# Feed-forward weight groups whose low half is finished by an accumulating DMA: matmul order on the tensor engine and the placement of the negated copy on the scalar engine

A Trainium2 kernel in raw Bass, reviewed for correctness before it was run.

## The reference

~~~python
import jax, jax.numpy as jnp
from jax import lax
import numpy as np
D_MODEL = 2048
BATCH = 1
SEQ = 256
DEPTH = 1
D_FF = 5632
CONV_WIDTH = 1024
CONV_K = 3
N_HEADS = 16
N_KV = 4
GROUP = N_HEADS // N_KV
HEAD_DIM = 64
ATTN_WIDTH = N_HEADS * HEAD_DIM
MIX_WIDTH = CONV_WIDTH + ATTN_WIDTH
KV_WIDTH = N_KV * HEAD_DIM
CMP_BLOCK = 32
CMP_STRIDE = 16
CMP_HIDDEN = 256
SLC_BLOCK = 64
SLC_TOPK = 16
N_LOCAL = 2
WINDOW = 512
Q_BLOCK = 128
N_GATES = 3
ROPE_THETA = 10000.0
EPS = 1e-6
NEG = -1e30
FORCE = 1e9
IN_WIDTH = 3 * CONV_WIDTH + ATTN_WIDTH + 6 * KV_WIDTH + N_GATES * N_HEADS
kernel_name = "hybrid_conv_nsa_macaron"
def rmsnorm(x, g):
    xf = x.astype(jnp.float32)
    y = xf * lax.rsqrt(jnp.mean(xf * xf, axis=-1, keepdims=True) + EPS)
    return (y * g.astype(jnp.float32)).astype(x.dtype)
def swiglu(h, wg, wu, wd):
    return (jax.nn.silu(h @ wg) * (h @ wu)) @ wd
def rope_tables(s):
    pos = jnp.arange(s, dtype=jnp.float32)
    inv = ROPE_THETA ** (-jnp.arange(0, HEAD_DIM, 2, dtype=jnp.float32) / HEAD_DIM)
    ang = pos[:, None] * inv[None, :]
    return jnp.cos(ang), jnp.sin(ang)
def apply_rope(x, cos, sin):
    x1, x2 = jnp.split(x, 2, axis=-1)
    c = cos[None, :, None, :]
    s = sin[None, :, None, :]
    return jnp.concatenate([x1 * c - x2 * s, x2 * c + x1 * s], axis=-1).astype(x.dtype)
def masked_softmax(s, mask):
    s = jnp.where(mask, s.astype(jnp.float32), NEG)
    return jax.nn.softmax(s, axis=-1) * mask
def short_conv_mixer(h, b_gate, c_gate, conv_w):
    u = c_gate * h
    y = lax.conv_general_dilated(
        u, conv_w[:, None, :].astype(u.dtype), window_strides=(1,),
        padding=[(CONV_K - 1, 0)], dimension_numbers=("NWC", "WIO", "NWC"),
        feature_group_count=CONV_WIDTH)
    return b_gate * y
def compress(tok, w1, w2, pe):
    s = tok.shape[1]
    n_cmp = (s - CMP_BLOCK) // CMP_STRIDE + 1
    idx = jnp.arange(n_cmp)[:, None] * CMP_STRIDE + jnp.arange(CMP_BLOCK)[None, :]
    blocks = tok[:, idx] + pe[None, None, :, None, :]
    hid = jax.nn.gelu(jnp.einsum('bnlhd,ldf->bnhf', blocks, w1))
    return jnp.einsum('bnhf,fd->bnhd', hid, w2)
def nsa_attention(q, kc, vc, ks, vs, kw, vw, gates):
    bsz, s = q.shape[0], q.shape[1]
    n_cmp = kc.shape[1]
    n_slc = s // SLC_BLOCK
    top_k = min(SLC_TOPK, n_slc)
    n_qb = s // Q_BLOCK
    q = (q * (HEAD_DIM ** -0.5)).reshape(bsz, s, N_KV, GROUP, HEAD_DIM)
    gates = gates.reshape(bsz, s, N_KV, GROUP, N_GATES)
    cmp_start = jnp.arange(n_cmp) * CMP_STRIDE
    cmp_end = cmp_start + CMP_BLOCK - 1
    slc_start = jnp.arange(n_slc) * SLC_BLOCK
    overlap = jnp.clip(jnp.minimum(cmp_start[:, None] + CMP_BLOCK, slc_start[None, :] + SLC_BLOCK)
                       - jnp.maximum(cmp_start[:, None], slc_start[None, :]), 0, None)
    overlap = overlap.astype(jnp.float32) / CMP_BLOCK
    ks_blk = ks.reshape(bsz, n_slc, SLC_BLOCK, N_KV, HEAD_DIM).transpose(0, 3, 1, 2, 4)
    vs_blk = vs.reshape(bsz, n_slc, SLC_BLOCK, N_KV, HEAD_DIM).transpose(0, 3, 1, 2, 4)
    kw_pad = jnp.pad(kw, ((0, 0), (WINDOW, 0), (0, 0), (0, 0)))
    vw_pad = jnp.pad(vw, ((0, 0), (WINDOW, 0), (0, 0), (0, 0)))
    bi = jnp.arange(bsz)[:, None, None, None]
    hi = jnp.arange(N_KV)[None, None, :, None]
    jblk = jnp.arange(n_slc)
    def block(c):
        s0 = c * Q_BLOCK
        qc = lax.dynamic_slice_in_dim(q, s0, Q_BLOCK, axis=1)
        gc = lax.dynamic_slice_in_dim(gates, s0, Q_BLOCK, axis=1)
        t = s0 + jnp.arange(Q_BLOCK)
        sc = jnp.einsum('bqhgd,bnhd->bqhgn', qc, kc)
        mc = (cmp_end[None, :] <= t[:, None])[None, :, None, None, :]
        pc = masked_softmax(sc, mc)
        o_cmp = jnp.einsum('bqhgn,bnhd->bqhgd', pc.astype(vc.dtype), vc)
        imp = jnp.einsum('bqhgn,nj->bqhj', pc, overlap)
        tb = t // SLC_BLOCK
        forced = (jblk[None, :] == 0) | ((jblk[None, :] <= tb[:, None])
                                         & (jblk[None, :] > tb[:, None] - N_LOCAL))
        valid = slc_start[None, :] <= t[:, None]
        imp = jnp.where(forced[None, :, None, :], FORCE, imp)
        imp = jnp.where(valid[None, :, None, :], imp, NEG)
        top_val, top_idx = lax.top_k(imp, top_k)
        sel_ok = top_val > 0.5 * NEG
        k_sel = ks_blk[bi, hi, top_idx]
        v_sel = vs_blk[bi, hi, top_idx]
        k_sel = k_sel.reshape(bsz, Q_BLOCK, N_KV, top_k * SLC_BLOCK, HEAD_DIM)
        v_sel = v_sel.reshape(bsz, Q_BLOCK, N_KV, top_k * SLC_BLOCK, HEAD_DIM)
        pos = top_idx[..., None] * SLC_BLOCK + jnp.arange(SLC_BLOCK)
        ms = sel_ok[..., None] & (pos <= t[None, :, None, None, None])
        ms = ms.reshape(bsz, Q_BLOCK, N_KV, 1, top_k * SLC_BLOCK)
        ss = jnp.einsum('bqhgd,bqhmd->bqhgm', qc, k_sel)
        ps = masked_softmax(ss, ms)
        o_slc = jnp.einsum('bqhgm,bqhmd->bqhgd', ps.astype(v_sel.dtype), v_sel)
        kwc = lax.dynamic_slice_in_dim(kw_pad, s0, Q_BLOCK + WINDOW, axis=1)
        vwc = lax.dynamic_slice_in_dim(vw_pad, s0, Q_BLOCK + WINDOW, axis=1)
        p = s0 - WINDOW + jnp.arange(Q_BLOCK + WINDOW)
        dist = t[:, None] - p[None, :]
        mw = ((dist >= 0) & (dist < WINDOW) & (p >= 0)[None, :])[None, :, None, None, :]
        sw = jnp.einsum('bqhgd,bkhd->bqhgk', qc, kwc)
        pw = masked_softmax(sw, mw)
        o_win = jnp.einsum('bqhgk,bkhd->bqhgd', pw.astype(vwc.dtype), vwc)
        o = gc[..., 0:1] * o_cmp + gc[..., 1:2] * o_slc + gc[..., 2:3] * o_win
        return o.reshape(bsz, Q_BLOCK, ATTN_WIDTH)
    out = lax.map(block, jnp.arange(n_qb))
    return out.transpose(1, 0, 2, 3).reshape(bsz, s, ATTN_WIDTH)
def hybrid_mixer(h, w_in, conv_w, cmp_k_w1, cmp_k_w2, cmp_k_pe, cmp_v_w1, cmp_v_w2,
                 cmp_v_pe, conv_out_norm, attn_out_norm, w_out, cos, sin):
    bsz, s, _ = h.shape
    proj = h @ w_in
    sizes = [CONV_WIDTH, CONV_WIDTH, CONV_WIDTH, ATTN_WIDTH] + [KV_WIDTH] * 6
    cuts = list(np.cumsum(sizes))
    (c_h, c_b, c_c, q, k_c, v_c, k_s, v_s, k_w, v_w, g) = jnp.split(proj, cuts, axis=-1)
    y_conv = short_conv_mixer(c_h, c_b, c_c, conv_w)
    hd = lambda a, n: a.reshape(bsz, s, n, HEAD_DIM)
    q = apply_rope(hd(q, N_HEADS), cos, sin)
    k_c = apply_rope(hd(k_c, N_KV), cos, sin)
    k_s = apply_rope(hd(k_s, N_KV), cos, sin)
    k_w = apply_rope(hd(k_w, N_KV), cos, sin)
    kc = compress(k_c, cmp_k_w1, cmp_k_w2, cmp_k_pe)
    vc = compress(hd(v_c, N_KV), cmp_v_w1, cmp_v_w2, cmp_v_pe)
    gates = jax.nn.sigmoid(g).reshape(bsz, s, N_HEADS, N_GATES)
    y_attn = nsa_attention(q, kc, vc, k_s, hd(v_s, N_KV), k_w, hd(v_w, N_KV), gates)
    y = jnp.concatenate([rmsnorm(y_conv, conv_out_norm), rmsnorm(y_attn, attn_out_norm)], axis=-1)
    return y @ w_out
def setup_inputs(seed: int = 0) -> dict:
    key = jax.random.key(seed)
    ks = jax.random.split(key, 24)
    f32 = jnp.float32
    nrm = lambda k, shape, scale: (jax.random.normal(k, shape, f32) * scale)
    gain = lambda k, n: 1.0 + 0.02 * jax.random.normal(k, (DEPTH, n), f32)
    L = DEPTH
    return {
        "x": jax.random.normal(ks[0], (BATCH, SEQ, D_MODEL), f32),
        "ffn1_norm": gain(ks[1], D_MODEL),
        "ffn1_wg": nrm(ks[2], (L, D_MODEL, D_FF), D_MODEL ** -0.5),
        "ffn1_wu": nrm(ks[3], (L, D_MODEL, D_FF), D_MODEL ** -0.5),
        "ffn1_wd": nrm(ks[4], (L, D_FF, D_MODEL), D_FF ** -0.5),
        "mix_norm": gain(ks[5], D_MODEL),
        "w_in": nrm(ks[6], (L, D_MODEL, IN_WIDTH), D_MODEL ** -0.5),
        "conv_w": nrm(ks[7], (L, CONV_K, CONV_WIDTH), CONV_K ** -0.5),
        "cmp_k_w1": nrm(ks[8], (L, CMP_BLOCK, HEAD_DIM, CMP_HIDDEN), (CMP_BLOCK * HEAD_DIM) ** -0.5),
        "cmp_k_w2": nrm(ks[9], (L, CMP_HIDDEN, HEAD_DIM), CMP_HIDDEN ** -0.5),
        "cmp_k_pe": nrm(ks[10], (L, CMP_BLOCK, HEAD_DIM), 0.1),
        "cmp_v_w1": nrm(ks[11], (L, CMP_BLOCK, HEAD_DIM, CMP_HIDDEN), (CMP_BLOCK * HEAD_DIM) ** -0.5),
        "cmp_v_w2": nrm(ks[12], (L, CMP_HIDDEN, HEAD_DIM), CMP_HIDDEN ** -0.5),
        "cmp_v_pe": nrm(ks[13], (L, CMP_BLOCK, HEAD_DIM), 0.1),
        "conv_out_norm": gain(ks[14], CONV_WIDTH),
        "attn_out_norm": gain(ks[15], ATTN_WIDTH),
        "w_out": nrm(ks[16], (L, MIX_WIDTH, D_MODEL), MIX_WIDTH ** -0.5),
        "ffn2_norm": gain(ks[17], D_MODEL),
        "ffn2_wg": nrm(ks[18], (L, D_MODEL, D_FF), D_MODEL ** -0.5),
        "ffn2_wu": nrm(ks[19], (L, D_MODEL, D_FF), D_MODEL ** -0.5),
        "ffn2_wd": nrm(ks[20], (L, D_FF, D_MODEL), D_FF ** -0.5),
        "final_norm": 1.0 + 0.02 * jax.random.normal(ks[21], (D_MODEL,), f32),
    }
def reference(x, ffn1_norm, ffn1_wg, ffn1_wu, ffn1_wd, mix_norm, w_in, conv_w,
              cmp_k_w1, cmp_k_w2, cmp_k_pe, cmp_v_w1, cmp_v_w2, cmp_v_pe,
              conv_out_norm, attn_out_norm, w_out, ffn2_norm, ffn2_wg, ffn2_wu,
              ffn2_wd, final_norm):
    cos, sin = rope_tables(x.shape[1])
    for i in range(DEPTH):
        x = x + 0.5 * swiglu(rmsnorm(x, ffn1_norm[i]), ffn1_wg[i], ffn1_wu[i], ffn1_wd[i])
        x = x + hybrid_mixer(rmsnorm(x, mix_norm[i]), w_in[i], conv_w[i],
                             cmp_k_w1[i], cmp_k_w2[i], cmp_k_pe[i],
                             cmp_v_w1[i], cmp_v_w2[i], cmp_v_pe[i],
                             conv_out_norm[i], attn_out_norm[i], w_out[i], cos, sin)
        x = x + 0.5 * swiglu(rmsnorm(x, ffn2_norm[i]), ffn2_wg[i], ffn2_wu[i], ffn2_wd[i])
    return rmsnorm(x, final_norm)
_drawn_inputs = setup_inputs
def setup_inputs(seed=0):
    import zlib
    import numpy as np
    out = dict(_drawn_inputs(seed))
    spreads = {}
    factors = {'ffn1_norm': 5.03,
     'cmp_k_pe': 5.458,
     'conv_out_norm': 5.827,
     'attn_out_norm': 5.85,
     'ffn2_norm': 8.0,
     'final_norm': 2.747}
    for name, (base, spread) in spreads.items():
        noise = np.random.default_rng([zlib.crc32(name.encode()), seed]).standard_normal(out[name].shape)
        drawn = base * np.exp(spread * noise) if base else spread * noise
        out[name] = __import__('jax').numpy.asarray(drawn.astype(out[name].dtype))
    for name, factor in factors.items():
        out[name] = (out[name] * factor).astype(out[name].dtype)
    return out
~~~

## The kernel before

This version passed the check below.

Parts that the change does not touch are left out, as marked.

~~~python
import concourse.bass as bass
from concourse import mybir
from contextlib import ExitStack
F32 = mybir.dt.float32
F32R = mybir.dt.float32r
BF16 = mybir.dt.bfloat16
ALU = mybir.AluOpType
ACT = mybir.ActivationFunctionType
AX = mybir.AxisListType
P = 128
TOK = 256
NT = TOK // P
DM = 2048
FF = 5632
CH = 512
KD = DM // P
KF = FF // P
NFC = FF // CH
NDC = DM // CH
GK = 2
SLOTS = 4
CONV = 1024
CT = CONV // P
HEADS, KV, GRP, HD = 16, 4, 4, 64
CMP_BLOCK, CMP_STRIDE, CMP_HID = 32, 16, 256
NCMP = (TOK - CMP_BLOCK) // CMP_STRIDE + 1
NCP = 16
SQ = 32
QB = P // SQ
EPS = 1e-6
BIG = 1e30
JD = KD // GK
JF = KF // GK
JH = CT // GK
FFN_GROUPS = 2 * NFC * JD + NDC * JF
PART0 = [0, 6]
PARTN = [6, 5]
CHUNK_SLOTS = 2 * JD
QUADS = [4, 3]
GATE, UP, PAIR, PAIR2 = range(4)
FIRST = [(GATE, 0), (GATE, 1), (UP, 0), (UP, 1), (GATE, 4), (GATE, 5), (UP, 4), (UP, 5),
         (PAIR, 2), (PAIR2, 2), (GATE, 6), (GATE, 7), (PAIR, 3), (PAIR2, 3), (UP, 6), (UP, 7)]
CHUNK = [(GATE, 0), (GATE, 1), (GATE, 4), (GATE, 5), (GATE, 6), (PAIR, 2), (PAIR2, 2), (GATE, 7),
         (UP, 0), (UP, 1), (PAIR, 3), (PAIR2, 3), (UP, 4), (UP, 5), (UP, 6), (UP, 7)]
CHUNK3 = [(GATE, 0), (GATE, 4), (GATE, 5), (GATE, 6), (PAIR, 1), (PAIR2, 1), (GATE, 7), (UP, 0),
          (PAIR, 2), (PAIR2, 2), (UP, 4), (UP, 5), (PAIR, 3), (PAIR2, 3), (UP, 6), (UP, 7)]
THREE = (2, 3, 4, 5, 6, 7, 8, 9, 10)
MOVED_AT = (0, 1, 2, 3)
LATE = (0,) + THREE
H_QUAD = {1: 0, 2: 1, 3: 2}
PAIRS = 2
def chunk_table(n):
    return FIRST if n == 0 else CHUNK3 if n in THREE else CHUNK
def chunk_pairs(n):
    return [p for p, (kind, _) in enumerate(chunk_table(n)) if kind == PAIR]
LEFT, RIGHT = GATE, UP
HALF0 = [(LEFT, 0), (LEFT, 2), (LEFT, 4), (LEFT, 6), (LEFT, 8), (PAIR, 1), (PAIR2, 1), (LEFT, 9),
         (RIGHT, 0), (RIGHT, 2), (PAIR, 3), (PAIR2, 3), (RIGHT, 4), (RIGHT, 6), (PAIR, 5), (PAIR2, 5),
         (RIGHT, 8), (LEFT, 10), (LEFT, 11), (RIGHT, 9), (PAIR, 7), (PAIR2, 7), (RIGHT, 10), (RIGHT, 11)]
DOWN = [[HALF0, HALF0],
        [[(LEFT, 0), (LEFT, 2), (LEFT, 4), (LEFT, 6), (LEFT, 7), (PAIR, 1), (PAIR2, 1), (RIGHT, 0),
          (RIGHT, 2), (RIGHT, 4), (PAIR, 3), (PAIR2, 3), (LEFT, 8), (LEFT, 9), (PAIR, 5), (PAIR2, 5),
          (RIGHT, 6), (RIGHT, 7), (RIGHT, 8), (RIGHT, 9)],
         [(LEFT, 0), (LEFT, 2), (LEFT, 4), (LEFT, 5), (LEFT, 6), (LEFT, 7), (LEFT, 8), (LEFT, 9),
          (PAIR, 1), (PAIR2, 1), (RIGHT, 0), (RIGHT, 2), (PAIR, 3), (PAIR2, 3)]
         + [(RIGHT, q) for q in (4, 5, 6, 7, 8, 9)]]]
HALF = [len(DOWN[part][0]) for part in range(2)]
def down_job(part):
    return [(h, p, kind, q) for h in range(NDC // 2) for p, (kind, q) in enumerate(DOWN[part][h])]
def chunk_slot(n):
    return CHUNK_SLOTS * n + (len(down_job(0)) if n >= PART0[1] else 0)
def down_slot(part, h=0):
    return chunk_slot(PART0[part] + PARTN[part] - 1) + CHUNK_SLOTS + h * HALF[part]
def left_end(part, h):
    return max(p for p, (kind, _) in enumerate(DOWN[part][h]) if kind in (LEFT, PAIR2)) + 1
def last_pair(part, h):
    return max(p for p, (kind, _) in enumerate(DOWN[part][h]) if kind == PAIR)
def left_steps(part):
    table = {}
    for h in range(NDC // 2):
        for k in range(5):
            at = h * HALF[part] + left_end(part, h) + 2 + k
            table.setdefault(min(at, 2 * HALF[1] - 1) if part else at, []).append((h, k))
    return table
def pairs():
    slots, jobs = [], []
    for part in range(2):
        for n in range(PART0[part], PART0[part] + PARTN[part]):
            slots += [chunk_slot(n) + p for p in chunk_pairs(n)]
            jobs.append(n)
        for h in range(NDC // 2):
# ... lines 92 to 94 left out
PAIR_SLOTS, PAIR_JOBS = pairs()
# ... lines 96 to 104 left out
def moved_slots():
    return [FFN0[f] + chunk_slot(n) + p for f in range(2) for n in THREE for p in MOVED_AT]
def moves(c):
    return sum(1 for m in MOVED if m <= c and m % SLOTS == c % SLOTS)
def resid(stage, n):
    return NT * (stage * NDC + n + 1)
MIX0 = FFN_GROUPS
N_IN = 11
IN_COL = [4096, 3072, 3584, 4608, 5120, 2560, 512, 2048, 0, 1536, 1024]
KC, Q0, Q1, KS, KW, CC_UP, CH_UP, CC_LO, CH_LO, CB_UP, CB_LO = range(N_IN)
GU_AT = 3
X0_AT = 22
TURN_STEPS = [0, 1, 2, 3, 14]
# ... lines 118 to 129 left out
MIX_ORDER = mixer_order()
AT = {key: MIX0 + n for n, key in enumerate(MIX_ORDER)}
FFN0 = [0, MIX0 + len(MIX_ORDER)]
END = FFN0[1] + FFN_GROUPS
MOVED = moved_slots()
OUT0 = AT[("out", 1), 0]
WARM = [7, 6]
TICK0 = AT[("in", CH_UP), 4]
UNITS = NT * KV
PARK_AT = [AT[("in", Q0), 0] + 2 * n for n in range(2 * NDC)]
BACK_AT = [OUT0 - 1 + n for n in range(2 * NDC)]
# ... lines 141 to 146 left out
GATE_COL = 5632
NG = 3 * HEADS
CONV_K_ORDER = [2, 3, 0, 1]
V_FFN1, V_MIX, V_FFN2, V_CONVW, V_GC, V_GA, V_PEK, V_PEV, NVEC = 0, 16, 32, 48, 72, 80, 88, 104, 120
C_ID, C_CAUSAL, C_CMASK, C_BMASK, C_VALID, C_COS, C_SIN, C_ONE = 0, 128, 256, 288, 292, 294, 422, 550
NCONST = 551
RS_FFN1, RS_MIX, RS_CONV, RS_ATT, RS_FFN2, RS_FINAL = range(6)
TICKS = GRP * (UNITS - 1) + 10
# ... lines 155 to 192 left out
def build_program(nc, a, out):
    USE, EXTRA, seen = mixer_banks()
    X_USE = {4: (0, NDC, seen[4]), 5: (0, NDC, seen[5])}
# ... lines 196 to 207 left out
    x_parked = nc.dram_tensor("x_parked", (NT, P, DM), F32, kind="Internal").ap().rearrange("t p d -> p t d")
# ... lines 209 to 345 left out
    with ctx:
        ps = ctx.enter_context(nc.psum_tensor("ps", [P, 8, CH], F32))
        sem = lambda n: ctx.enter_context(nc.semaphore(n))
# ... lines 349 to 467 left out
        dve_step = sem("dve_step")
        def landed_value(c, i=None, per=0):
            extra = sum(AT[("cmp",), j] <= c and AT[("cmp",), j] % SLOTS == c % SLOTS for j in range(JD))
            return count(16 * (c // SLOTS + 1 + extra), i, 16 * per // SLOTS)
# ... lines 472 to 475 left out
        def _(sp):
            def load(c, src, halves=None):
                if c >= SLOTS:
                    sp.wait_ge(lo_ready, c - SLOTS + 1)
                for f in range(2):
                    if c - SLOTS - FFN0[f] in PAIR_SLOTS:
                        sp.wait_ge(t_ready, pair_no(f, c - SLOTS) + 1)
                s = c % SLOTS
                if halves is None:
                    sp.dma_start(raw[:, s, :, :], src).then_inc(landed[s], 16)
                else:
                    sp.dma_start(raw[:, s, :, 0:CMP_HID], halves[0]).then_inc(landed[s], 16)
                    sp.dma_start(raw[:, s, :, CMP_HID:CH], halves[1]).then_inc(landed[s], 16)
            def load_x(n):
                lo = n * CH
                if n == 0:
                    lo = CH // 2
                    sp.dma_start(x[:, :, 0:lo], x_in[:, :, 0:lo]).then_inc(x_half_landed, 16)
                    sp.dma_start(raw[:, 0, 0, :], wg[0][:, 0, 0:CH]).then_inc(w_half_landed, 16)
                sp.dma_start(x[:, :, lo:n * CH + CH], x_in[:, :, lo:n * CH + CH]).then_inc(x_landed[n], 16)
            def ffn(f):
                c0 = FFN0[f]
                for p, (kind, q) in enumerate(FIRST):
                    if f == 0 and p % 2 == 0 and p < 2 * NDC:
                        load_x(p // 2)
                    if f == 0 and p == 0:
                        sp.dma_start(raw[:, 0, 1, :], wg[0][:, 1, 0:CH]).then_inc(landed[0], 16)
                    else:
                        w = wg[f] if kind in (GATE, PAIR) else wu[f]
                        load(c0 + p, w[:, GK * q:GK * q + GK, 0:CH])
                for part in range(2):
# ... lines 507 to 514 left out
                    for g, (h, p, kind, q) in enumerate(down_job(part)):
                        n = 2 * h + (kind in (RIGHT, PAIR2))
                        if f == part == 1 and h == 0 and kind == RIGHT and q == 0:
                            sp.wait_ge(group_done, c)
                            sp.dma_start(g_fin[:, :], a["final_norm"].partition_broadcast(P)).then_inc(g_fin_landed, 16)
                        k = 4 * PART0[part] + GK * q
# ... lines 521 to 551 left out
        def _(pool):
# ... lines 553 to 582 left out
            def remainder(f, n, p):
                c = FFN0[f] + chunk_slot(n) + p
                s, (kind, q) = c % SLOTS, chunk_table(n)[p]
                w = (wg if kind == GATE else wu)[f]
                pool.wait_ge(minus_ready, MOVED.index(c) + 1)
                pool.dma_start(w_lo[:, s, 1, :], w[:, GK * q + 1, n * CH:n * CH + CH],
                               accum_op=ALU.add).then_inc(lo_moved[s], 16)
            def ffn(f):
                for n in range(1, NFC):
                    early = [p for p in MOVED_AT if p < 4] if n in THREE else []
                    late = [p for p in MOVED_AT if p >= 4] if n in THREE else []
                    for p in early:
                        remainder(f, n, p)
                    if n != PART0[1]:
                        gu_blocks(f, n - 1)
                    for p in late:
                        remainder(f, n, p)
                    if n == PART0[1] - 1 or n == NFC - 1:
                        gu_blocks(f, n)
            ffn(0)
            pool.wait_ge(group_done, MIX0)
            pool.memset(blk_f, 0.0).then_inc(pads_zero, 1)
            def weigh(m):
                t, h = divmod(m, HEADS)
                u, r = divmod(m, GRP)
                nk = (t + 1) * P
                if m == 0:
                    pool.wait_ge(gates_ready, 1)
                pool.wait_ge(rsum_ready, m + 1)
                for br in range(2):
                    p = prob[:, u % 2, r, br * nk:br * nk + nk]
                    ins = pool.tensor_scalar(p, p, sums[:, m, br:br + 1], gate[:, t, h, 1 + br:2 + br], ALU.mult,
                                             ALU.mult)
                ins.then_inc(p_scaled, 1)
            for m in range(NT * HEADS):
                weigh(m)
            ysq = lambda c: uT[:, c:c + 2, 0:TOK]
            pool.wait_ge(ysq_ready, 2)
            pool.tensor_tensor(ysq(4), ysq(4), ysq(6), ALU.add).then_inc(pool_step, 1)
            pool.wait_ge(ysq_ready, 4)
            pool.tensor_tensor(ysq(0), ysq(0), ysq(2), ALU.add).then_inc(pool_step, 1)
            pool.wait_ge(pool_step, 2)
            pool.tensor_tensor(ysq(0), ysq(0), ysq(4), ALU.add).then_inc(ysum_ready, 1)
            pool.wait_ge(att_sq_ready, 2)
            pool.tensor_tensor(att_sq[:, 0:4, :], att_sq[:, 0:4, :], att_sq[:, 4:8, :], ALU.add).then_inc(pool_step, 1)
            pool.wait_ge(pool_step, 3)
            pool.tensor_tensor(att_sq[:, 0:2, :], att_sq[:, 0:2, :], att_sq[:, 2:4, :], ALU.add).then_inc(att_sq_sum, 1)
            ffn(1)
        @block.tensor
        def _(pe):
            mm = nc.tensor.matmul
            def group(c, i, per, hi, lo, k, banks, first, last, tiles=range(NT), signal=group_done, opened=(), skip=False):
                pe.wait_ge(lo_ready, count(c + 1, i, per))
                s = c % SLOTS
                for kk in range(GK):
                    if kk and c in MOVED:
                        pe.wait_ge(lo_moved[s], 16 * moves(c))
                    for t, bank in enumerate(banks):
                        if t not in tiles:
                            continue
                        o = ps[:, bank, :]
                        x_hi = hi[:, k + kk, t * P:t * P + P]
                        x_lo = lo[:, k + kk, t * P:t * P + P]
                        begin = first and kk == 0 and t not in opened
                        mm(o, x_hi, w_hi[:, s, kk, :], start=begin, stop=False, skip_group_check=skip)
                        mm(o, x_hi, w_lo[:, s, kk, :], start=False, stop=False, skip_group_check=skip)
                        ins = mm(o, x_lo, w_hi[:, s, kk, :], start=False, stop=last and kk == GK - 1,
                                 skip_group_check=skip)
                if signal is not None:
                    ins.then_inc(signal, 1)
            def seven_products(f, c, hi, lo, k, s_hi, s_lo, job, first, last, i=None, opens=None, hold=None):
                s = c % SLOTS
                x = lambda kk, t: (hi[:, k + kk, t * P:t * P + P], lo[:, k + kk, t * P:t * P + P])
                sm = lambda n: (s_hi[:, n - 1, :], s_lo[:, n - 1, :])
                w = lambda u, kk: (w_hi[:, s + u, kk, :], w_lo[:, s + u, kk, :])
                d = lambda n: (wt_hi[:, n, :], wt_lo[:, n, :])
                def product(bank, left, right, start=False, stop=False):
                    o, (x_hi, x_lo), (y_hi, y_lo) = ps[:, bank, :], left, right
                    mm(o, x_hi, y_hi, start=start, stop=False, skip_group_check=True)
                    mm(o, x_hi, y_lo, start=False, stop=False, skip_group_check=True)
                    return mm(o, x_lo, y_hi, start=False, stop=stop, skip_group_check=True)
                no = pair_no(f, c)
                pe.wait_ge(lo_ready, count(c + 1, i, CHUNK_SLOTS))
                if first and job:
                    pe.wait_ge(prod_free, count(job, i, 1))
                product(PROD1, x(0, 0), w(0, 0), first, last)
                product(0, x(1, 0), w(0, 1), stop=last).then_inc(group_done, 1)
                pe.wait_ge(t_lo_ready, count(2 * no + 1, i, 2 * PAIRS))
                product(PROD5, sm(1), d(T1), first, last)
                if hold is not None:
                    hold()
                product(PROD7, sm(3), d(T3), first, last)
                pe.wait_ge(lo_ready, count(c + 2, i, CHUNK_SLOTS))
                product(2, sm(4), w(1, 1), start=first if opens is None else opens).then_inc(group_done, 1)
                pe.wait_ge(t_lo_ready, count(2 * no + 2, i, 2 * PAIRS))
                product(PROD6, sm(2), d(T2), first, last)
                product(1, x(1, 1), d(T4), stop=last).then_inc(pair_done, 1)
            def compressed_group(c, j):
                pe.wait_ge(lo_ready, c + 1)
                s = c % SLOTS
                for kk in range(GK):
                    for v in range(2):
# ... lines 685 to 688 left out
                        ins = mm(o, b, w_lo[:, s, kk, cols], start=False, stop=j == JD - 1 and kk == GK - 1)
                ins.then_inc(group_done, 1)
            def job(c, n, hi, lo, pair, i=None, per=0, after={}, before={}, ends=True, start=0):
                for j in range(start, n):
                    for f in before.get(j, ()):
# ... lines 694 to 728 left out
            def first_group():
                for kk in range(GK):
# ... lines 731 to 735 left out
                    for t in range(NT):
# ... lines 737 to 740 left out
                        ins = mm(o, x_lo, w_hi[:, 0, kk, :], start=False, stop=False, skip_group_check=True)
                ins.then_inc(group_done, 1)
            def x_operand(which, j):
                pe.wait_ge(free[4 + j % 2], operand_use(which, j % 2, j // 2) + 1)
# ... lines 745 to 752 left out
            def ffn(f):
# ... lines 754 to 762 left out
                for p, (kind, q) in enumerate(FIRST):
# ... lines 764 to 774 left out
                    if kind == PAIR:
                        first = p == chunk_pairs(0)[0]
                        seven_products(f, c + p, hT_hi, hT_lo, GK * q, hs_hi[:, H_QUAD[q], :, :],
                                       hs_lo[:, H_QUAD[q], :, :], job_no(f, 0), first, not first, opens=False,
                                       hold=(lambda: pe.wait_ge(vecs_ready, 2)) if f == 0 and first else None)
                    elif kind in (GATE, UP) and (f or p):
                        group(c + p, None, 0, hT_hi, hT_lo, GK * q, [2 * kind, 2 * kind + 1], q == 0,
# ... lines 782 to 895 left out
            def scores(m):
# ... lines 897 to 911 left out
                mm(o[:, :, nk - P:nk], ident_b[:, :], causal_b[:, :, :], start=False, stop=False)
                mm(o, q, k_lo[:, j, :, 0:nk], start=False, stop=True).then_inc(full[bank], 1)
            def prob_transposes(u, f):
                nk = (u // KV + 1) * P
# ... lines 916 to 1027 left out
            def mixer():
# ... lines 1029 to 1057 left out
                for (job, j), c in AT.items():
                    n = job[-1]
                    if job[0] == "in":
# ... lines 1061 to 1066 left out
                        if n == 0:
                            x_operand(1, j)
                        banks = [2 * (n % 2), 2 * (n % 2) + 1]
                        group(c, None, 0, hT_hi, hT_lo, GK * j, banks, j == 0, j == JD - 1)
                    elif job[0] == "cmp":
                        if j == 0:
# ... lines 1073 to 1076 left out
                    else:
                        if j == 0:
                            if n == 0:
                                pe.wait_ge(proj_done, projections(CB_LO))
                            elif n == 1:
                                pe.wait_ge(proj_done, projections(CB_UP))
                            else:
                                pe.wait_ge(resid_done, resid(R_CONV, n - 2))
                        if n == (1 if j < JH // 2 else 0):
                            pe.wait_ge(ycT_lo_ready, 2 * (j + 1))
                        if n == NDC:
                            pe.wait_ge(aT_lo_ready, 2 * (j + 1))
                        hi, lo, k = (ycT_hi, ycT_lo, CONV_K_ORDER[j]) if n < NDC else (aT_hi, aT_lo, j)
                        group(c, None, 0, hi, lo, GK * k, [2 * (n % 2), 2 * (n % 2) + 1], j == 0, j == JH - 1)
                    for f in after.get(c, ()):
                        f()
            pe.wait_ge(warm_ready, 1)
            warm_up(0)
            pe.wait_ge(ident_landed, 16)
            ffn(0)
            mixer()
            ffn(1)
        @block.scalar
        def _(act):
            steps = [0]
            def seq(ins):
                ins.then_inc(act_step, 1)
                steps[0] += 1
                act.wait_ge(act_step, steps[0])
            act.dma_start(consts[:, C_ID:C_ID + P], a["shape_consts"][:, C_ID:C_ID + P]).then_inc(ident_landed, 16)
            act.dma_start(vec_rows[V_FFN1:V_FFN1 + KD, :],
                          a["ffn1_norm"].rearrange("l (k p) -> (l k) p", p=P)).then_inc(gains_landed, 16)
            def vectors():
                act.wait_ge(vecs_full, 2)
                act.activation(vecs[:, KD:NVEC], ps[:, 7, KD:NVEC], ACT.Copy).then_inc(vecs_ready, 1)
                act.wait_ge(vecs_ready, 2)
            def hi(c, i=None, per=0):
                act.wait_ge(landed[c % SLOTS], landed_value(c, i, per))
                if c >= SLOTS:
                    act.wait_ge(group_done, count(c - SLOTS + 1, i, per))
                if c in MOVED:
                    act.activation(w_lo[:, c % SLOTS, 1, :], raw[:, c % SLOTS, 1, :], ACT.Copy,
                                   scale=-1.0).then_inc(minus_ready, 1)
                act.activation(w_hi[:, c % SLOTS, :, :], raw[:, c % SLOTS, :, :], ACT.Copy).then_inc(hi_ready, 1)
            def first_operands():
                for kk in range(2):
                    act.wait_ge((first_tile, full[4])[kk], 1)
                    act.activation(hT_hi[:, kk, :], ps[:, 2 + 2 * kk, kk * TOK:kk * TOK + TOK], ACT.Copy,
                                   scale=vecs[:, V_FFN1 + kk:V_FFN1 + kk + 1]).then_inc((first_hi, operand_hi)[kk], 1)
                    act.wait_ge((w_half_landed, landed[0])[kk], 16)
                    act.activation(w_hi[:, 0, kk, :], raw[:, 0, kk, :], ACT.Copy).then_inc((first_hi, hi_ready)[kk], 1)
            def job(c, n, i=None, per=0, after={}, start=0):
                for j in range(start, n):
                    hi(c + j, i, per)
                    for f in after.get(j, ()):
                        f()
            def scaled_operand(dst, tile0, vec0, banks):
                for b, (bank, n) in enumerate(banks):
                    act.wait_ge(full[bank], n + 1)
                    for kk in range(2):
                        k = tile0 + 2 * b + kk
                        ins = act.activation(dst[:, k, :], ps[:, bank, kk * TOK:kk * TOK + TOK], ACT.Copy,
                                             scale=vecs[:, vec0 + k:vec0 + k + 1])
                    ins.then_inc(operand_hi, 1)
            def x_operand(which, n, b=None):
                vec0 = (V_FFN1, V_MIX, V_FFN2)[which]
                for b in range(2) if b is None else (b,):
                    scaled_operand(hT_hi, 4 * n + 2 * b, vec0, [(4 + b, operand_use(which, b, n))])
            def square(phase, n, src_ready):
                src_ready()
                for t in range(NT):
                    ins = act.activation(junk[:, :], x[:, t, n * CH:n * CH + CH], ACT.Square,
                                         accum_out=ssq[:, phase, t, n:n + 1])
                    seq(ins)
                act.sem_inc(ssq_done, 1)
            def x_square(phase, n, resid):
# ... lines 1153 to 1160 left out
            def hi_pair2(c, i=None):
                s = c % SLOTS
                act.wait_ge(landed[s], landed_value(c, i, CHUNK_SLOTS))
                act.wait_ge(group_done, count(c - SLOTS + 1, i, CHUNK_SLOTS))
                act.activation(w_hi[:, s, 1, :], raw[:, s, 1, :], ACT.Copy).then_inc(hi_ready, 1)
            def slot(f, c, kind, i=None):
                if kind == PAIR2:
                    hi_pair2(c, i)
                    wt_high(f, c - 1, 1, i)
                else:
                    hi(c, i, CHUNK_SLOTS)
                    if kind == PAIR:
                        wt_high(f, c, 0, i)
            def product1_copy(f, key, last, i=None):
                job = job_no(f, key)
                act.wait_ge(pair_done, count(pair_no(f, last) + 1, i, PAIRS))
                if job:
                    act.wait_ge(prod_used, count(job, i, 1))
                act.activation(z[:, 0, :], ps[:, PROD1, :], ACT.Copy).then_inc(prod1_copied, 1)
            def hs_high(f, late):
                sl = slice(0, 1) if late else slice(1, 3)
                act.wait_ge(hs_ready, 2 * f + late + 1)
                act.activation(hs_hi[:, sl, :, :], hs[:, sl, :, :], ACT.Copy).then_inc(hs_hi_ready, 1)
            def silu(f, n, i=None, tiles=range(NT)):
                if n == 0:
                    act.wait_ge(rs_done, (RS_FFN2 if f else RS_FFN1) + 1)
                else:
                    act.wait_ge(gu_squares, count(NFC * f + n, i, 1))
                for t in tiles:
                    act.wait_ge(gate_added, count(2 * (NFC * f + n) + t + 1, i, 2))
                    act.activation(gu[:, t, :], ps[:, t, :], ACT.Silu,
                                   scale=rs[:, RS_FFN2 if f else RS_FFN1, t:t + 1]).then_inc(silu_done, 1)
            def late_silu(f, n, t):
                if t == 0:
                    product1_copy(f, n, FFN0[f] + chunk_slot(n) + chunk_pairs(n)[-1])
                silu(f, n, tiles=(t,))
            def gu_operand(f, n, i=None):
                act.wait_ge(gu_moved, count(16 * QB * QB * (NFC * f + n + 1), i, 16 * QB * QB))
                part = int(n >= PART0[1])
                k = 4 * (n - PART0[part])
                dst = guT_hi[:, k:k + 4, :] if i is None else guT_hi[:, bass.ds(i * 4 + k, 4), :]
                act.activation(dst.rearrange("p k (g s) -> p k g s", s=SQ),
                               gu_raw[:, :, :, :].rearrange("p t a (k s) -> p k (t a) s", s=SQ),
                               ACT.Copy).then_inc(gu_hi, 1)
            def gs_high(n, quad, i=None):
                q = n - PART0[int(n >= PART0[1])]
                if quad is not None:
                    act.wait_ge(gs_ready, count(quad + 1, i, 1))
                    dst, src = [buf[:, q, :, :] if i is None else buf[:, bass.ds(i + q, 1), :, :].rearrange(
                        "p q s t -> p (q s) t") for buf in (gs_hi, gs)]
                    act.activation(dst, src, ACT.Copy).then_inc(gs_hi_ready, 1)
            def ffn(f):
                c = FFN0[f]
                phase = RS_FFN2 if f else RS_FFN1
                if f == 0:
                    def x_ready(n):
                        act.wait_ge(x_landed[n], 16)
                        if n == 0:
                            act.wait_ge(x_half_landed, 16)
                            act.wait_ge(warm_done, 2)
                    sq = [lambda n=n: square(RS_FFN1, n, lambda: x_ready(n)) for n in range(NDC)]
                    op = [lambda n=n: x_operand(0, n) for n in range(NDC)]
                    first_operands()
                    x_operand(0, 0, 1)
                    after = {2: [op[1]], 4: [op[2]], 6: [lambda: hs_high(0, 0), op[3]], 7: [sq[0]],
                             10: [vectors, sq[1]], 11: [sq[2]], 14: [sq[3]], 15: [lambda: root(RS_FFN1)]}
                else:
                    after = {2: [lambda: x_square(RS_FFN2, NDC - 1, resid(R_ATT, NDC - 1))], 3: [lambda: hs_high(1, 0)],
                             5: [lambda: x_operand(2, NDC - 1)], 6: [lambda: root(RS_FFN2)]}
                for p, (kind, _) in enumerate(FIRST):
                    if f or p:
                        slot(f, c + p, kind)
                    for g in after.get(p, ()):
                        g()
                def chunk(n, i=None):
                    c = FFN0[f] + chunk_slot(n)
                    gu_at = 9 if n in THREE else 12
                    for p, (kind, _) in enumerate(chunk_table(n)):
                        slot(f, c + p, kind, i)
                        if n - 1 in LATE and n != PART0[1] and p < NT:
                            late_silu(f, n - 1, p)
                        if n == 1 and p == 8:
# ... lines 1243 to 1281 left out
            def projected(jb):
                act.wait_ge(group_done, done("in", jb))
                if jb == 0:
                    act.wait_ge(rs_done, RS_MIX + 1)
# ... lines 1286 to 1289 left out
                for t in range(NT):
# ... lines 1291 to 1298 left out
                    else:
                        buf, half = {KC: (p_kvc, 0), CC_UP: (p_cc, 0), CH_UP: (p_h, 1), CB_UP: (p_b, 1),
                                     CC_LO: (p_cc, 0), CB_LO: (p_b, 0)}[jb]
                        dst = buf[:, t, half * CH:half * CH + CH]
                    act.activation(dst, src, ACT.Copy, scale=rs[:, RS_MIX, t:t + 1]).then_inc(proj_done, 1)
            def q_operand(n):
                bank, u = USE["q", n]
                act.wait_ge(full[bank], u + 1)
                act.activation(qT[:, 2 * n:2 * n + 2, :], ps[:, bank, :].rearrange("p (k t) -> p k t", k=2),
                               ACT.Copy, scale=-HD ** -0.5).then_inc(free[bank], 1)
                act.wait_ge(free[bank], u + 1)
                act.sem_inc(qT_ready, 1)
# ... lines 1311 to 1337 left out
            def gate_w_load():
                act.wait_ge(group_done, MIX0)
                act.dma_start(w_gate[:, :, :], w_in[:, :, GATE_COL:GATE_COL + NG]).then_inc(gate_w_landed, 16)
            def gate_weights():
# ... lines 1342 to 1352 left out
            def gate_exp():
                act.wait_ge(gates_scaled, 1)
                act.activation(den[:, :, :, :], den[:, :, :, :], ACT.Exp, scale=-1.0).then_inc(gates_exp, 1)
            def exps(m):
                t = m // HEADS
# ... lines 1358 to 1374 left out
            def prob_high(u, f):
                bank, use = USE["PT", u, f]
                act.wait_ge(full[bank], use + 1)
                if f == 0:
# ... lines 1379 to 1381 left out
                    else:
                        act.wait_ge(group_done, done("cmp"))
                act.activation(pT_hi[:, f, :], ps[:, bank, :], ACT.Copy).then_inc(pT_hi_ready, 1)
            def shift_halves(u):
# ... lines 1386 to 1397 left out
            def conv_tap0(n):
                bank, u = USE["cu", n]
                act.wait_ge(free[bank], u + 1)
                for c in (2 * n, 2 * n + 1):
                    act.activation(cv(c), uT[:, c, 0:TOK], ACT.Copy,
                                   scale=vecs[:, V_CONVW + c:V_CONVW + c + 1]).then_inc(tap0_ready, 1)
            def conv_squares(n):
                act.wait_ge(conv_ready, {2: 1, 3: 2, 0: 3, 1: 4}[n])
                act.activation(uT[:, 2 * n:2 * n + 2, 0:TOK], cv_pair(n), ACT.Square).then_inc(ysq_ready, 1)
            def conv_operand(n):
# ... lines 1408 to 1410 left out
                for c in (2 * n, 2 * n + 1):
                    act.activation(ycT_hi[:, c, :], cv(c), ACT.Copy,
                                   scale=vecs[:, V_GC + c:V_GC + c + 1]).then_inc(ycT_hi_ready, 1)
            def gelu_copy():
                act.wait_ge(group_done, done("cmp"))
                act.wait_ge(ks_roped, 1)
                for v in range(2):
# ... lines 1418 to 1420 left out
            def gelu():
                act.wait_ge(gelu_in, 2)
                act.activation(hid[:, 1, 0:CMP_HID], hid[:, 1, 0:CMP_HID], ACT.Exp,
                               scale=-1.5957691216057308).then_inc(gelu_exp, 1)
            def compressed_exp():
                act.wait_ge(cdiff_ready, 2)
                act.activation(pc[:, :, :, :], pc[:, :, :, :], ACT.Exp, scale=-1.0).then_inc(cexp_ready, 1)
            def compressed_operand(t):
                bank, u = USE["pcT", t]
# ... lines 1430 to 1441 left out
            def att_operand(n):
                act.wait_ge(y_att_ready, 1)
                for c in (2 * n, 2 * n + 1):
                    act.activation(aT_hi[:, c, :], yT[:, c, :], ACT.Copy,
                                   scale=vecs[:, V_GA + c:V_GA + c + 1]).then_inc(aT_hi_ready, 1)
            def mixer():
                after = {}
# ... lines 1449 to 1526 left out
            for t in range(NT):
# ... lines 1528 to 1538 left out
                act.activation(y_fin[:, t, cols], y_fin[:, t, cols], ACT.Copy,
                               scale=rs[:, RS_FINAL, t:t + 1]).then_inc(final_act, 1)
                act.wait_ge(final_act, t + 1)
                act.dma_start(y_out[:, t, cols], y_fin[:, t, cols]).then_inc(stored, 16)
        @block.vector
        def _(dve):
# ... lines 1545 to 1550 left out
            stt = nc.vector.scalar_tensor_tensor
            def lo(c, i=None, per=0):
                dve.wait_ge(hi_ready, count(c + 1, i, per))
                s = c % SLOTS
# ... lines 1555 to 1571 left out
            OP_X = {0: 0, 1: 2 * NDC, 2: 2 * (2 * NDC)}
            def scaled_operand(hi_t, lo_t, tile0, vec0, banks, op0):
                for b, bank in enumerate(banks):
                    dve.wait_ge(operand_hi, op0 + b + 1)
# ... lines 1576 to 1598 left out
            def weight_sums(f, c, i=None):
                s, no = c % SLOTS, pair_no(f, c)
                for u in range(2):
                    dve.wait_ge(landed[s + u], landed_value(c + u, i, CHUNK_SLOTS))
                if no:
                    dve.wait_ge(pair_done, count(no, i, PAIRS))
# ... lines 1605 to 1668 left out
            def up_products(f, n, i=None):
                dve.wait_ge(group_done, count(FFN0[f] + chunk_slot(n) + CHUNK_SLOTS, i, CHUNK_SLOTS))
                dve.wait_ge(prod_free, count(job_no(f, n) + 1, i, 1))
                tt(ps[:, 2:4, :], ps[:, 2:4, :], z[:, :, :], ALU.add).then_inc(prod_used, 1)
                dve.wait_ge(prod_used, count(job_no(f, n) + 1, i, 1))
            def left_residual(f, part, h, step):
# ... lines 1675 to 1682 left out
                if step == 0:
                    dve.wait_ge(group_done, FFN0[f] + down_slot(part, h) + left_end(part, h))
                    dve.wait_ge(prod1_copied, job + 1)
                    for t in range(NT):
# ... lines 1687 to 1709 left out
            def right_residual(f, h):
                dve.wait_ge(group_done, FFN0[f] + down_slot(0, h) + HALF[0])
                cols = slice((2 * h + 1) * CH, (2 * h + 2) * CH)
                for t in range(NT):
# ... lines 1714 to 1751 left out
            def gu_transpose(f, n, i=None):
# ... lines 1753 to 1756 left out
                ins.then_inc(gu_squares, 1)
            def residual(n, done, pair, scale):
                dve.wait_ge(group_done, done)
                for t in range(NT):
                    xs = x[:, t, n * CH:n * CH + CH]
# ... lines 1762 to 2007 left out
            def conv_input_lower():
                dve.wait_ge(proj_done, projections(CC_LO))
                dve.wait_ge(group_done, done("in", CH_LO))
                for t in range(NT):
                    stt(out=p_h[:, t, 0:CH], in0=ps[:, 2 * (CH_LO % 2) + t, :], scalar=rs[:, RS_MIX, t:t + 1],
# ... lines 2013 to 2206 left out
            for t in range(NT):
                if t == 0:
                    dve.wait_ge(first_tile_done, 1)
                else:
                    dve.wait_ge(group_done, END)
                xs = x[:, t, DM - CH:DM]
                stt(out=xs, in0=ps[:, 2 + t, :], scalar=0.5, in1=xs, op0=ALU.mult,
# ... lines 2214 to 2245 left out
_INS = ['x', 'ffn1_norm', 'ffn1_wg', 'ffn1_wu', 'ffn1_wd', 'mix_norm', 'w_in', 'conv_w', 'cmp_k_w1', 'cmp_k_w2',
        'cmp_k_pe', 'cmp_v_w1', 'cmp_v_w2', 'cmp_v_pe', 'conv_out_norm', 'attn_out_norm', 'w_out', 'ffn2_norm',
        'ffn2_wg', 'ffn2_wu', 'ffn2_wd', 'final_norm']
def kernel(**inputs):
# ... lines 2250 to 2255 left out
    for name in _INS + ["shape_consts"]:
        v = shape_constants() if name == "shape_consts" else _np.ascontiguousarray(inputs[name])
        arrays[f"in_{name}_dram"] = v
        args[name] = nc.dram_tensor(f"in_{name}_dram", v.shape, _mybir.dt.from_np(v.dtype), kind="ExternalInput").ap()
    out = nc.dram_tensor("out_0_dram", (1, TOK, DM), _mybir.dt.from_np(_np.dtype("float32")),
# ... lines 2261 to 2265 left out
~~~

## The change

For slots in `MOVED`, row 1 of the low weight half is made by a negated copy on ScalarE and an accumulating DMA from the Pool queue, and the matmuls used to stop half-way through the group to wait for that DMA. The change issues every product with `w_hi` first, for both token tiles and both k rows, and takes the `w_lo` products last, so the DMA has more time to land. It also splits the negated copy out as `minus(c)`, made once per slot. `late_silu` issues it for slot 1 of the next chunk before the SiLU of tile 0, so that slot's DMA can start sooner.

~~~diff
--- before.py
+++ after.py
@@ -44,10 +44,10 @@
          (UP, 0), (UP, 1), (PAIR, 3), (PAIR2, 3), (UP, 4), (UP, 5), (UP, 6), (UP, 7)]
 CHUNK3 = [(GATE, 0), (GATE, 4), (GATE, 5), (GATE, 6), (PAIR, 1), (PAIR2, 1), (GATE, 7), (UP, 0),
           (PAIR, 2), (PAIR2, 2), (UP, 4), (UP, 5), (PAIR, 3), (PAIR2, 3), (UP, 6), (UP, 7)]
 THREE = (2, 3, 4, 5, 6, 7, 8, 9, 10)
+LATE = (0,) + THREE
 MOVED_AT = (0, 1, 2, 3)
-LATE = (0,) + THREE
 H_QUAD = {1: 0, 2: 1, 3: 2}
 PAIRS = 2
 def chunk_table(n):
     return FIRST if n == 0 else CHUNK3 if n in THREE else CHUNK
@@ -633,11 +633,25 @@
             mm = nc.tensor.matmul
             def group(c, i, per, hi, lo, k, banks, first, last, tiles=range(NT), signal=group_done, opened=(), skip=False):
                 pe.wait_ge(lo_ready, count(c + 1, i, per))
                 s = c % SLOTS
+                if c in MOVED:
+                    for t, bank in enumerate(banks):
+                        for kk in range(GK):
+                            begin = first and kk == 0 and t not in opened
+                            mm(ps[:, bank, :], hi[:, k + kk, t * P:t * P + P], w_hi[:, s, kk, :], start=begin,
+                               stop=False, skip_group_check=skip)
+                            mm(ps[:, bank, :], lo[:, k + kk, t * P:t * P + P], w_hi[:, s, kk, :], start=False,
+                               stop=False, skip_group_check=skip)
+                    for kk in range(GK):
+                        if kk:
+                            pe.wait_ge(lo_moved[s], 16 * moves(c))
+                        for t, bank in enumerate(banks):
+                            ins = mm(ps[:, bank, :], hi[:, k + kk, t * P:t * P + P], w_lo[:, s, kk, :], start=False,
+                                     stop=last and kk == GK - 1, skip_group_check=skip)
+                    ins.then_inc(signal, 1)
+                    return
                 for kk in range(GK):
-                    if kk and c in MOVED:
-                        pe.wait_ge(lo_moved[s], 16 * moves(c))
                     for t, bank in enumerate(banks):
                         if t not in tiles:
                             continue
                         o = ps[:, bank, :]
@@ -1109,15 +1123,22 @@
             def vectors():
                 act.wait_ge(vecs_full, 2)
                 act.activation(vecs[:, KD:NVEC], ps[:, 7, KD:NVEC], ACT.Copy).then_inc(vecs_ready, 1)
                 act.wait_ge(vecs_ready, 2)
+            minus_made = set()
+            def minus(c):
+                if c not in MOVED or c in minus_made:
+                    return
+                minus_made.add(c)
+                act.wait_ge(landed[c % SLOTS], landed_value(c))
+                act.wait_ge(group_done, c - SLOTS + 1)
+                act.activation(w_lo[:, c % SLOTS, 1, :], raw[:, c % SLOTS, 1, :], ACT.Copy,
+                               scale=-1.0).then_inc(minus_ready, 1)
             def hi(c, i=None, per=0):
+                minus(c)
                 act.wait_ge(landed[c % SLOTS], landed_value(c, i, per))
                 if c >= SLOTS:
                     act.wait_ge(group_done, count(c - SLOTS + 1, i, per))
-                if c in MOVED:
-                    act.activation(w_lo[:, c % SLOTS, 1, :], raw[:, c % SLOTS, 1, :], ACT.Copy,
-                                   scale=-1.0).then_inc(minus_ready, 1)
                 act.activation(w_hi[:, c % SLOTS, :, :], raw[:, c % SLOTS, :, :], ACT.Copy).then_inc(hi_ready, 1)
             def first_operands():
                 for kk in range(2):
                     act.wait_ge((first_tile, full[4])[kk], 1)
@@ -1192,8 +1213,9 @@
                                    scale=rs[:, RS_FFN2 if f else RS_FFN1, t:t + 1]).then_inc(silu_done, 1)
             def late_silu(f, n, t):
                 if t == 0:
                     product1_copy(f, n, FFN0[f] + chunk_slot(n) + chunk_pairs(n)[-1])
+                    minus(FFN0[f] + chunk_slot(n + 1) + 1)
                 silu(f, n, tiles=(t,))
             def gu_operand(f, n, i=None):
                 act.wait_ge(gu_moved, count(16 * QB * QB * (NFC * f + n + 1), i, 16 * QB * QB))
                 part = int(n >= PART0[1])
~~~

## The check

The check is the build for the chip, then a run in the instruction-level simulator with its race detector on. The run must end, and the outputs must be finite and agree with the reference within bounds. The ways it can end:

A. it passes
B. a data race: two accesses to the same memory (SBUF, PSUM or DRAM) that nothing orders, a PSUM bank conflict among them
C. a semaphore race: a wait that different increments can meet, or an increment or clear that is not ordered with a wait and can change what the wait sees
D. deadlock or hang: instructions wait on each other for ever, whether the build finds the cycle, the simulator stops, or the run times out
E. NaN or inf turns up in an output or on the way
F. wrong values: finite, but they differ from the reference by more than the check allows
G. a read of memory that was never written or still holds another tile's data, or an access out of bounds
H. the build refuses the kernel: no space, an operand or instruction that the hardware rules do not allow, or a check of the builder such as low-precision accumulation
I. the chip stops the program with an error

## The review, before the run

**Matmul order in `group`.** Banks 0 and 1 are each opened by the first `w_hi` product (`begin`), and everything after adds. All three product kinds are still issued for both rows and tiles, with `stop`, where `last` is set, on the last `w_lo` product of each bank. `lo_ready` covers both rows of `w_hi` and row 0 of `w_lo`; row 1 of `w_lo` is read only after `pe.wait_ge(lo_moved[s], 16 * moves(c))`. `group_done` rides on the last matmul, and the Trainium skill's page on PSUM says matmuls complete in program order, so slot reuse stays guarded. Only the fp32 summation order changes, which is negligible.

**Dropped arguments.** The new branch ignores `tiles` and calls `ins.then_inc(signal, 1)` without the None test. `MOVED` holds only positions 0 to 3 of chunks 2 to 10, all GATE groups in `CHUNK3`. The visible `first_tile_done` suggests the tile split belongs to the final output groups. The chunk calls are not shown, so a build error remains possible.

**`minus` from `hi`.** It has the same waits, order and single increment as before. `minus_made` keeps one `minus_ready` per slot, as `MOVED.index(c) + 1` on Pool requires.

**`minus` from `late_silu` inside `chunk(n)`, n = 3, 4, 5, 7 to 10.** With base c, the call names slot c+1.
- It waits for `group_done >= c-2`. `product1_copy` has already waited for the last pair (positions 12 and 13), whose second `group_done` gives exactly c-2.
- The load of c+1 needs `lo_ready >= c-2`, also already met.
- Row 1 of `w_lo` in that slot was last read by `product(2, sm(4), w(1, 1))`, which carries that increment.
- Slot c's own minus came just before, so the `minus_ready` order holds.

This use is safe. For n = 1 the slot is not in `MOVED` and the call returns.

**`late_silu` for the last chunk of a part.** This deserves the least trust. `LATE` contains 5 and 10, yet chunk 6 excludes itself with `n != PART0[1]`, so chunk 5's SiLU is issued somewhere else. The down projection's LEFT groups reuse banks 0 and 1, and `HALF0` leaves q = 10 and 11 (chunk 5's tiles) until positions 17 and 18. That fits a `late_silu(f, 5, t)` among the first down slots. The lines are not shown, but the helper bundles exactly what is needed there.

With n = 5 the new line computes `chunk_slot(6) + 1`. `len(down_job(0))` is 48, so `chunk_slot(6)` = 96 + 48 = 144 and the slot is 145. Chunk 6 is in `THREE`, so 145 is in `MOVED` and the guard does not return.

The down projection begins at slot 96. ScalarE would then wait for `landed[1] >= 16 * (145 // 4 + 1)` = 592. The load of slot 97 brings that semaphore only to 400. SP cannot load 101 until `lo_ready >= 98`, which needs VectorE's `lo(97)`, which needs ScalarE's own `hi(97)` behind the blocked wait. The following wait, `group_done >= 142`, is equally out of reach.

ScalarE, VectorE, SP and PE would then wait in a ring for ever. Calling the helper at the end of chunk 5 gives the same ring. For n = 10 the computed slot is 225, outside `MOVED`, and harmless. With the new line as it stands, only a direct `product1_copy` plus `silu` for chunk 5 avoids the hang.

**Remaining checks.**
- Raw slot reuse: SP waits on `lo_ready`, which follows `hi_ready`, which ScalarE raises after both reads.
- The accumulating DMA still starts only after `minus_ready`, and its `lo_moved` counts are unchanged.
- Moving the `LATE` line has no effect.
- No new buffer, dtype or bound appears.

Chances: A 0.28, B 0.03, C 0.02, D 0.58, E 0.01, F 0.02, G 0.01, H 0.04, I 0.01.
Forecast: D.

## The result

The version deadlocked.

~~~text
DeadlockException: Deadlock detected!
simulate(): machine quiescent with 9 timeline(s) still parked — deadlock:
  core 0 I-12128: parked on SemWait { wait: SyncWait { sync_type: semaphore, id: 101, ant_name: Some("landed1"), wait_mode: sem_ge_imm, wait_value: Some(592), wait_reg: None }, receive_overhead_ns: 4 }
  core 0 I-15596: parked on SemWait { wait: SyncWait { sync_type: semaphore, id: 104, ant_name: Some("hi_ready"), wait_mode: sem_ge_imm, wait_value: Some(98), wait_reg: None }, receive_overhead_ns: 7 }
  core 0 I-15597: parked on DeviceAcquire { device: Engine { engine: DVE, component: WAIT_STAGE }, role: OTHER, parts: DeviceParts { mask: 65535, mode: 0 } }
  core 0 I-15599: parked on DeviceAcquire { device: Engine { engine: DVE, component: WAIT_STAGE }, role: OTHER, parts: DeviceParts { mask: 65535, mode: 0 } }
  core 0 I-15601: parked on DeviceAcquire { device: Engine { engine: DVE, component: WAIT_STAGE }, role: OTHER, parts: DeviceParts { mask: 65535, mode: 0 } }
  core 0 I-15603: parked on DeviceAcquire { device: Engine { engine: DVE, component: WAIT_STAGE }, role: OTHER, parts: DeviceParts { mask: 65535, mode: 0 } }
  core 0 I-1725: parked on SemWait { wait: SyncWait { sync_type: semaphore, id: 147, ant_name: Some("gu_squares"), wait_mode: sem_ge_imm, wait_value: Some(6), wait_reg: None }, receive_overhead_ns: 8 }
  core 0 I-349: parked on SemWait { wait: SyncWait { sync_type: semaphore, id: 105, ant_name: Some("lo_ready"), wait_mode: sem_ge_imm, wait_value: Some(98), wait_reg: None }, receive_overhead_ns: 0 }
  core 0 I-3596: parked on SemWait { wait: SyncWait { sync_type: semaphore, id: 145, ant_name: Some("silu_done"), wait_mode: sem_ge_imm, wait_value: Some(12), wait_reg: None }, receive_overhead_ns: 12 }
  Core 0: SP waits for DVE, DVE waits for ACT, ACT waits for SP.
  Core 0: SP is stuck at I-349 (DMACopy, kernel.py:485): lo_ready (Sem105) is 97 and must be >= 98. DVE I-15596 (TensorTensor, kernel.py:1578) would add 1, but DVE is stuck at it; 558 more instructions would add to it.
  Core 0: DVE is stuck at I-15596 (TensorTensor, kernel.py:1578): hi_ready (Sem104) is 97 and must be >= 98. ACT I-12135 (Activation, kernel.py:1141) would add 1, but comes 5 instructions after I-12128, where ACT is stuck; 558 more instructions would add to it.
  Core 0: ACT is stuck at I-12128 (EventSemaphore, just before kernel.py:1134): landed1 (Sem101) is 400 and must be >= 592. SP I-349 (DMACopy, kernel.py:485) would add 16, but SP is stuck at it; 140 more instructions would add to it.
[cut]
~~~

## The repair

A later version passed the same check. Against the failing version:

~~~diff
--- before.py
+++ after.py
@@ -1208,19 +1208,20 @@
                 else:
                     act.wait_ge(gu_squares, count(NFC * f + n, i, 1))
                 for t in tiles:
                     act.wait_ge(gate_added, count(2 * (NFC * f + n) + t + 1, i, 2))
                     act.activation(gu[:, t, :], ps[:, t, :], ACT.Silu,
                                    scale=rs[:, RS_FFN2 if f else RS_FFN1, t:t + 1]).then_inc(silu_done, 1)
             def late_silu(f, n, t):
                 if t == 0:
                     product1_copy(f, n, FFN0[f] + chunk_slot(n) + chunk_pairs(n)[-1])
-                    minus(FFN0[f] + chunk_slot(n + 1) + 1)
+                    if n + 1 not in (PART0[1], NFC):
+                        minus(FFN0[f] + chunk_slot(n + 1) + 1)
                 silu(f, n, tiles=(t,))
             def gu_operand(f, n, i=None):
                 act.wait_ge(gu_moved, count(16 * QB * QB * (NFC * f + n + 1), i, 16 * QB * QB))
                 part = int(n >= PART0[1])
                 k = 4 * (n - PART0[part])
                 dst = guT_hi[:, k:k + 4, :] if i is None else guT_hi[:, bass.ds(i * 4 + k, 4), :]
                 act.activation(dst.rearrange("p k (g s) -> p k g s", s=SQ),
                                gu_raw[:, :, :, :].rearrange("p t a (k s) -> p k (t a) s", s=SQ),
                                ACT.Copy).then_inc(gu_hi, 1)
~~~

## Why

**Fault.** The line `minus(FFN0[f] + chunk_slot(n + 1) + 1)` in `late_silu` takes slot 1 of the next chunk to be the next slot in the stream. At the end of part 0 it is not, because the down projection's 48 slots lie in between.

**Which slot.** For f = 0 and n = 5, `chunk_slot(6)` = 16·6 + 48 = 144, so the call names 145. Chunk 6 is in `THREE` and position 1 is in `MOVED_AT`, so the guard in `minus` does not return. `landed_value(145)` is 16·(36 + 1) = 592 on `landed[1]`. Within this feed-forward pass only slot 145 gives that value. This is the tool's wait: `landed1 (Sem101) is 400 and must be >= 592`, just before kernel.py:1134, the negated copy in `minus`.

**Where each engine stood, in code order.** `down_slot(0, 0)` is 96.
- ACT: `hi_ready` at 97 means the high halves of slots 0 to 96 were made. Next stands the wait for 145, and after it `hi(97)`, the tool's I-12135 at line 1141.
- DVE: `lo(96)` was done. `lo(97)` waits for `hi_ready` >= 98.
- SP: `landed1` at 400 = 16·25 means the load of 97 had landed. The load of 101 waits for `lo_ready` >= 98. The load of 145 comes later in SP's program.

**The ring.** ACT needs twelve more loads into raw slot 1 (101, 105, …, 145; 592 − 400 = 192 = 12·16). SP needs DVE's `lo(97)`. DVE needs ACT's `hi(97)`, which stands behind the blocked wait. The tool says the same: `SP waits for DVE, DVE waits for ACT, ACT waits for SP.` The waits for `silu_done` >= 12 and `gu_squares` >= 6 are victims: 12 needs both SiLU tiles of chunk 5, and tile 0's comes after `minus` in `late_silu`.

The calls made inside chunks 3, 4 and 5 named the slot right after the one ACT had just converted. The run passed them.

**Repair.** `if n + 1 not in (PART0[1], NFC):` skips the call for n = 5. The negated copy for 145 is then made by the `minus(c)` at the head of `hi(145)`, since `minus_made` does not hold it yet, and in the order Pool counts on `minus_ready`. The ring is gone, so this is a cure. The same guard covers the second pass (FFN0[1] + 145), which the failing run never reached.

The `NFC` half is not needed for this fault. For n = 10 the slot would be 176 + 48 + 1 = 225, which is not in `MOVED`, so `minus` would return at once.

The reordered matmuls in `group`, the split of `minus` out of `hi` and the moved `LATE` line stay in the version that passes, so they are not the cause.

**Not settled.** The line that calls `late_silu` for chunk 5 is left out above. Its place, after `hi(96)` and before `hi(97)`, follows from the semaphore values. The engines of the two victim waits are not named. The later wait `group_done >= 142` was never reached, though it too would have been out of reach.

## On a chip

The kernel would hang on a chip too: the ring is made of real semaphore waits in the engines' own programs, and nothing in it depends on simulator timing. The Trainium skill's "Debugging Trainium Hangs" gives an unsatisfiable set of semaphore waits as a cause of kernel hangs, and such a run would end in a runtime timeout; no chip run is shown.

## The review in hindsight

The review forecast D and named the ring with its numbers: slot 145, `landed[1]` stuck at 400 against 592, the load of 101 behind `lo_ready >= 98`, and `hi(97)` behind the blocked wait. The deciding step was to ask where chunk 5's SiLU is issued, since `LATE` contains 5 while chunk 6 excludes it with `n != PART0[1]`. From the places of q = 10 and 11 in `HALF0` it inferred a `late_silu` among the first down slots, and then put n = 5 into the new line. The run confirms that place.

One small flaw: it says "ScalarE, VectorE, SP and PE would then wait in a ring for ever". The tool's ring has three members, ACT, DVE and SP, and PE is not needed to close it. The 0.28 left for A rested on the call line that is left out above.

## What to carry to other kernels

When a wait is hoisted ahead of other work on an in-order engine, list every call of the helper that now contains it, and work out the awaited index at each boundary of the schedule as well as in the steady state. "The next chunk" may lie dozens of slots ahead where another phase is placed between. Then ask whether the producer of that index can get there without work that stands behind the wait on the same engine; if it cannot, the kernel deadlocks.
